# A change to a kernel

A Trainium2 kernel in raw Bass. Each change is traced through the code before it is run; then its result is given, and at the end why.

## The inputs

From the reference program:

~~~python
D_MODEL = 1024
BATCH = 1
SEQ = 1024
DEPTH = 1
DEC_BATCH = 1
DEC_SEQ = 64
PAST_LEN = 512
CHUNK = 64
D_MIX = D_MODEL
POOL_WINDOWS = (2, 4, 8, 16)
POOL_GROUPS = len(POOL_WINDOWS)
POOL_WIDTH = D_MIX // 2
POOL_GROUP_DIM = POOL_WIDTH // POOL_GROUPS
POOL_HIST = max(POOL_WINDOWS) - 1
SB_WIDTH = D_MIX - POOL_WIDTH
SB_HEAD_DIM = 64
SB_HEADS = SB_WIDTH // SB_HEAD_DIM
QBLOCK = 128
N_GROUPS = 4
EXPERTS_PER_GROUP = 4
N_EXPERTS = N_GROUPS * EXPERTS_PER_GROUP
TOP_K = 2
D_EXPERT = D_MODEL // 4
ALPHA = (2 * DEPTH) ** 0.25
BETA = (8 * DEPTH) ** -0.25
LN_EPS = 1e-5
kernel_name = "hybrid_pool_stickbreak_hmoe_stream_step"
_drawn_inputs = setup_inputs
def setup_inputs(seed: int = 0) -> dict:
    key = jax.random.key(seed)
    ks = jax.random.split(key, 24)
    def nrm(k, shape, scale=1.0):
        return jax.random.normal(k, shape, jnp.float32) * scale
    d = D_MODEL
    col_scale = jnp.concatenate([
        jnp.full((POOL_WIDTH,), BETA, jnp.float32),
        jnp.ones((2 * SB_WIDTH,), jnp.float32),
        jnp.full((SB_WIDTH,), BETA, jnp.float32)])
    return {
        'x_prompt': nrm(ks[0], (BATCH, SEQ, d)),
        'x_sample': nrm(ks[1], (DEC_BATCH, DEC_SEQ, d)),
        'c_prompt': nrm(ks[2], (BATCH, d)),
        'c_sample': nrm(ks[3], (DEC_BATCH, d)),
        'cache_k': nrm(ks[4], (DEPTH, DEC_BATCH, PAST_LEN, SB_HEADS, SB_HEAD_DIM)),
        'cache_v': nrm(ks[5], (DEPTH, DEC_BATCH, PAST_LEN, SB_HEADS, SB_HEAD_DIM), BETA),
        'state_pool': nrm(ks[6], (DEPTH, DEC_BATCH, POOL_HIST, POOL_WIDTH), BETA),
        'w_mod': nrm(ks[7], (DEPTH, d, 6 * d), 0.1 * d ** -0.5),
        'b_mod': nrm(ks[8], (DEPTH, 6 * d), 0.02),
        'w_in': nrm(ks[9], (DEPTH, d, POOL_WIDTH + 3 * SB_WIDTH), d ** -0.5) * col_scale,
        'w_pool': nrm(ks[10], (DEPTH, POOL_GROUPS, POOL_GROUP_DIM, POOL_GROUP_DIM), POOL_GROUP_DIM ** -0.5),
        'pool_scale': 1.0 + nrm(ks[11], (DEPTH, POOL_WIDTH), 0.1),
        'w_out': nrm(ks[12], (DEPTH, D_MIX, d), BETA * D_MIX ** -0.5),
        'ln1_g': 1.0 + nrm(ks[13], (DEPTH, d), 0.05),
        'ln1_b': nrm(ks[14], (DEPTH, d), 0.02),
        'ln2_g': 1.0 + nrm(ks[15], (DEPTH, d), 0.05),
        'ln2_b': nrm(ks[16], (DEPTH, d), 0.02),
        'w_group': nrm(ks[17], (DEPTH, d, N_GROUPS), d ** -0.5),
        'b_group': nrm(ks[18], (DEPTH, N_GROUPS), 0.01),
        'w_router': nrm(ks[19], (DEPTH, d, N_EXPERTS), d ** -0.5),
        'b_router': nrm(ks[20], (DEPTH, N_EXPERTS), 0.01),
        'w_up': nrm(ks[21], (DEPTH, N_EXPERTS, d, 2 * D_EXPERT), d ** -0.5),
        'w_down': nrm(ks[22], (DEPTH, N_EXPERTS, D_EXPERT, d), BETA * D_EXPERT ** -0.5),
    }
def setup_inputs(seed=0):
    import zlib
    import numpy as np
    out = dict(_drawn_inputs(seed))
    spreads = {}
    factors = {'cache_k': 5.884,
     'cache_v': 2.904,
     'state_pool': 3.453,
     'ln2_b': 2.859,
     'b_group': 6.268,
     'b_router': 26.479}
    for name, (base, spread) in spreads.items():
        noise = np.random.default_rng([zlib.crc32(name.encode()), seed]).standard_normal(out[name].shape)
        drawn = base * np.exp(spread * noise) if base else spread * noise
        out[name] = __import__('jax').numpy.asarray(drawn.astype(out[name].dtype))
    for name, factor in factors.items():
        out[name] = (out[name] * factor).astype(out[name].dtype)
    return out
~~~

## The kernel

This version passes the check below. Parts that the changes do not touch are left out, as marked.

~~~python
from contextlib import ExitStack, contextmanager
import concourse.bass as bass
from concourse import mybir
ALU = mybir.AluOpType
ACT = mybir.ActivationFunctionType
AX_X = mybir.AxisListType.X
F32 = mybir.dt.float32
F32R = mybir.dt.float32r
BF16 = mybir.dt.bfloat16
I32 = mybir.dt.int32
P = 128
D = 1024
KC = D // P
SEQ, DEC = 1024, 64
NT = SEQ + DEC
PT = SEQ // P
TILES = PT + 1
# ... lines 18 to 20 left out
NMOD = 6 * D
# ... lines 22 to 24 left out
EPS = 1e-5
ALPHA = 2.0 ** 0.25
# ... lines 27 to 29 left out
NG, EPG, NE = 4, 4, 16
DE = 256
SLOT_TILES = (2 * NT - NE) // P + NE
SLOT_TILES_MIN = -(-2 * NT // P)
# ... lines 34 to 36 left out
def rows(i):
    return P if i < PT else DEC
# ... lines 39 to 50 left out
        self.sem, self.n, self.turns = sem, 0, 0
# ... lines 52 to 59 left out
def turns(eng, count, per):
    before = {t: t.n for t in per}
# ... lines 62 to 69 left out
def build(nc, x_prompt, x_sample, c_prompt, c_sample, cache_k, cache_v, state_pool,
# ... lines 71 to 75 left out
    mod_d = dram("mod_d", [2, NMOD])
    x1_d = dram("x1_d", [NT, D])
    hn2_d = dram("hn2_d", [NT + P, D])
    ff_d = dram("ff_d", [NT + P, D])
    with ExitStack() as outer:
# ... lines 81 to 83 left out
        psum = outer.enter_context(nc.psum_tensor("psum", [P, 8, 512], F32))
        logits = osb("logits", [P, TILES, NLOG])
        mhalf = osb("mhalf", [P, 16])
# ... lines 87 to 97 left out
def block_a(nc, ident, mhalf, psum, proj, utail, mod_d, x_prompt, x_sample, c_prompt, c_sample,
            w_mod, b_mod, w_in, state_pool):
    with ExitStack() as ctx:
        def sb(name, shape, dt=F32):
            return ctx.enter_context(nc.sbuf_tensor(name, shape, dt))
        def sem(name):
            return ctx.enter_context(nc.semaphore(name))
# ... lines 105 to 375 left out
    for order, i in enumerate((PT,) + tuple(range(PT))):
# ... lines 377 to 398 left out
    order = {"S": 0, "N": 1, "M0": 2, "M1": 3, "P": 4, "T0": 5, "T1": 6, "R": 7}
    for u in at:
        at[u].sort(key=lambda x: order[x[0]])
    over = [x for u in sorted(at) if u > UNITS for x in at.pop(u)]
# ... lines 403 to 407 left out
def block_b(nc, ident, mhalf, psum, proj, utail, logits, mod_d, x1_d, hn2_d, x_prompt, x_sample,
# ... lines 409 to 412 left out
    with ExitStack() as ctx:
        def sb(name, shape, dt=F32):
            return ctx.enter_context(nc.sbuf_tensor(name, shape, dt))
        def sem(name):
            return ctx.enter_context(nc.semaphore(name))
# ... lines 418 to 430 left out
        psc, ve, rs = small[:, 0:4], small[:, 4:6], small[:, 6:8]
# ... lines 432 to 463 left out
        wo_hi_ready, wo_split, mix_hi_ready, mix_lo_ready = map(sem, ("wo_hi_ready", "wo_split", "mix_hi_ready", "mix_lo_ready"))
        b_const0, b_const = map(sem, ("b_const0", "b_const"))
        kv_turned, k_copied, v_copied = map(sem, ("kv_turned", "k_copied", "v_copied"))
        k_stored = [sem("k_stored0"), sem("k_stored1")]
        out_stored = sem("out_stored")
        tail_turned, tail_copied = map(sem, ("tail_turned", "tail_copied"))
        pool_mixed, pool_copied = map(sem, ("pool_mixed", "pool_copied"))
        z_done, stay_ready, take_ready, left_ready, a_ready = map(sem, ("z_done", "stay_ready", "take_ready", "left_ready", "a_ready"))
        a_turned, aT_copied, pv_done, att_copied = map(sem, ("a_turned", "aT_copied", "pv_done", "att_copied"))
        mix_done, mix_copied = map(sem, ("mix_done", "mix_copied"))
        xb_loaded, res_ready, b_dve = map(sem, ("xb_loaded", "res_ready", "b_dve"))
        var_ready, rstd_ready = map(sem, ("var_ready", "b_rstd_ready"))
        n1_ready, x1_mid, x1_ready, n2_ready, hn2_mid, hn2_ready = map(sem, ("n1_ready", "x1_mid", "x1_ready", "n2_ready", "hn2_mid", "hn2_ready"))
        x1_stored = [sem("x1_stored0"), sem("x1_stored1")]
        hn2_stored = [sem("hn2_stored0"), sem("hn2_stored1")]
        h_turned, h_copied, logits_done, logits_copied = map(sem, ("h_turned", "h_copied", "logits_done", "logits_copied"))
# ... lines 480 to 483 left out
        zeros_ready, ff_zeroed = map(sem, ("zeros_ready", "ff_zeroed"))
# ... lines 485 to 488 left out
        def _(sp):
            sp.dma_start(kc, cache_k[0, 0].rearrange("(s p) h d -> p s (h d)", p=P)).then_inc(kc_loaded, 16)
            for t in range(TILES):
# ... lines 492 to 497 left out
                if t == 3:
# ... lines 499 to 503 left out
                    sp.dma_start(blog[:, 0:NG], b_group[0].partition_broadcast(P)).then_inc(w_loaded, 16)
                    sp.dma_start(blog[:, NG:NLOG], b_router[0].partition_broadcast(P)).then_inc(w_loaded, 16)
# ... lines 506 to 520 left out
            for j in range(TILES):
# ... lines 522 to 529 left out
                sp.dma_start(x1_d[j * P:j * P + rows(j), :].rearrange("p (k c) -> p k c", c=P), tile_of(j)).then_inc(x1_stored[j % 2], 16)
# ... lines 531 to 540 left out
        def _(pool):
# ... lines 542 to 545 left out
            pool.memset(logits[:, PT, :], 0.0).then_inc(b_const, 1)
# ... lines 547 to 556 left out
            for j in range(TILES):
                r, s = rows(j), j % 2
                pool.wait_ge(var_ready, 2 * j + 1)
                pool.tensor_tensor(rs[:, 0:1], ve[:, 0:1], mhalf[:, 0:1], ALU.pow).then_inc(rstd_ready, 1)
                x = tile_of(j)
                pool.wait_ge(n1_ready, j + 1)
                if j < LATE:
                    pool.tensor_tensor(x, x, by_chunk(l1g)[0:r], ALU.mult).then_inc(x1_mid, 1)
                    pool.wait_ge(x1_mid, j + 1)
                pool.tensor_tensor(x, x, by_chunk(l1b)[0:r], ALU.add).then_inc(x1_ready, 1)
                pool.wait_ge(var_ready, 2 * j + 2)
                pool.tensor_tensor(rs[:, 1:2], ve[:, 1:2], mhalf[:, 0:1], ALU.pow).then_inc(rstd_ready, 1)
# ... lines 569 to 573 left out
                if j < LATE:
                    pool.tensor_tensor(x, x, by_chunk(sc2)[0:r], ALU.mult).then_inc(hn2_mid, 1)
                    pool.wait_ge(hn2_mid, j + 1)
                pool.tensor_tensor(x, x, by_chunk(shift)[0:r], ALU.add).then_inc(hn2_ready, 1)
            pool.wait_ge(ff_zeroed, 48)
        @block.tensor
        def _(pe):
# ... lines 581 to 655 left out
            def mix(j, half):
                r, bank = rows(j), mix_bank(j, half)
# ... lines 658 to 668 left out
            def turn_h(j, half):
                r, bank = rows(j), turn_bank(j, half)
# ... lines 671 to 705 left out
        def _(act):
            for t in range(TILES):
# ... lines 708 to 711 left out
                act.activation(k_st[0:r, s, :], psum[0:r, 2 * s, :], ACT.Copy).then_inc(k_copied, 1)
            act.wait_ge(w_loaded, 16 * 7)
            act.wait_ge(tail_turned, 1)
            for b in range(2):
                act.activation(tail_st[:, b, :], psum[0:HIST, 4 + b, :], ACT.Copy).then_inc(tail_copied, 1)
            act.wait_ge(tail_turned, 2)
            act.activation(k_old, psum[:, 0:4, :], ACT.Copy).then_inc(tail_copied, 1)
# ... lines 719 to 731 left out
            def copy_pool(n):
                g, (t0, w) = n // 3, POOL_PIECES[n % 3]
                act.wait_ge(pool_mixed, n + 1)
                act.activation(proj[:, g, t0:t0 + w], psum[:, 7, 0:w], ACT.Copy, scale=psc[:, g:g + 1]).then_inc(pool_copied, 1)
            def copy_aT(u):
# ... lines 737 to 739 left out
                for h in range(2):
# ... lines 741 to 744 left out
                    act.activation(aT[0:m, s, h, 0:nb, 0:r], src, ACT.Copy).then_inc(aT_copied, 1)
            def mix_high(j):
# ... lines 747 to 752 left out
                act.activation(mixin[j][:, 0, :, 0:r], proj[:, 0:KC, j * P:j * P + r], ACT.Copy).then_inc(mix_hi_ready, 1)
            def copy_h(j, half):
                r = rows(j)
                act.wait_ge(h_turned, 2 * j + half + 1)
# ... lines 757 to 759 left out
                act.activation(hn2T[:, 4 * half:4 * half + 4, 0:r], src, ACT.Copy).then_inc(h_copied, 1)
# ... lines 761 to 775 left out
        def _(dve):
# ... lines 777 to 785 left out
            def weights(u):
# ... lines 787 to 798 left out
                dve.tensor_tensor(take[0:r, s, :, 0:n], take[0:r, s, :, 0:n], left[0:r, :, at + 1:at + 1 + n], ALU.mult).then_inc(a_ready, 1)
# ... lines 800 to 804 left out
            def split_wo(k):
# ... lines 806 to 810 left out
                dve.tensor_tensor(wo_lo[:, k, :], raw, wo_hi[:, k, :].bitcast(F32), ALU.subtract).then_inc(wo_split, 1)
            def mix_low(j):
                r = rows(j)
                dve.wait_ge(mix_hi_ready, j + 1)
                dve.tensor_tensor(mixin[j][:, 1, :, 0:r], proj[:, 0:KC, j * P:j * P + r], mixin[j][:, 0, :, 0:r].bitcast(F32),
                                  ALU.subtract).then_inc(mix_lo_ready, 1)
            def copy_mix(j, half):
                r = rows(j)
                dve.wait_ge(mix_done, 2 * j + half + 1)
# ... lines 820 to 824 left out
                dve.tensor_tensor(tile_of(j)[:, 4 * half:4 * half + 4, :], by_chunk(psum[0:r, mix_bank(j, half), :]), by_chunk(gate),
                                  ALU.mult).then_inc(mix_copied, 1)
            def moments(j, which):
# ... lines 828 to 832 left out
                dve.tensor_scalar(ve[0:r, which:which + 1], mv1[0:r, which, 1:2], EPS, None, ALU.add).then_inc(var_ready, 1)
            def residual(j):
# ... lines 835 to 837 left out
                dve.scalar_tensor_tensor(out=x, in0=by_chunk(xb)[0:r], scalar=ALPHA, in1=x, op0=ALU.mult, op1=ALU.add).then_inc(res_ready, 1)
# ... lines 839 to 858 left out
            def copy_logits(j):
                r = rows(j)
                dve.wait_ge(logits_done, j + 1)
                dve.tensor_tensor(logits[0:r, j, :], psum[0:r, 7, 0:NLOG], blog[0:r, :], ALU.add).then_inc(logits_copied, 1)
# ... lines 863 to 877 left out
def block_c(nc, ident, mhalf, psum, logits, mod_d, x1_d, hn2_d, ff_d, w_up, w_down, ln2_g, ln2_b,
            y_prompt, y_sample):
    with ExitStack() as ctx:
        def sb(name, shape, dt=F32):
            return ctx.enter_context(nc.sbuf_tensor(name, shape, dt))
        def sem(name):
            return ctx.enter_context(nc.semaphore(name))
# ... lines 885 to 887 left out
        TC = SLOT_TILES + 4
        UP, DN = KC * 2 * DE, 2 * D
        WE = UP + DN
        we_rows, we_hi = one_room(nc, ctx, [P, NW * WE], ("we_rows", F32), ("we_hi", F32R))
        we_raw, we_lo = one_room(nc, ctx, [P, NW * WE], ("we_raw", F32), ("we_lo", F32R))
        xg = sb("xg", [P, 2, D])
# ... lines 894 to 908 left out
        sel = [sb("sel1", [P, TILES, NE]), sb("sel2", [P, TILES, NE])]
        el = sb("el", [P, TILES, EPG])
        tmp4 = sb("tmp4", [P, TILES, EPG])
        l1, l2 = sb("l1", [P, TILES, 1]), sb("l2", [P, TILES, 1])
        best = sb("best", [P, TILES, 1])
# ... lines 914 to 922 stand in the diff
        base = sb("base", [P, NE])
        sv = sb("sv", [P, TILES, NE])
        slotf = sb("slotf", [P, TILES, 2])
# ... lines 926 to 934 left out
        ont_rows, ont = one_room(nc, ctx, [P, TILES, 2, 3, TC], ("ont_rows", F32), ("ont", F32R))
# ... lines 936 to 947 left out
        cumi = sb("cumi", [P, NE], I32)
        ntile = sb("ntile", [P, 1], I32)
        ids = sb("ids", [P, TC], I32)
        idst = sb("idst", [P, 2], I32)
        idsy = sb("idsy", [P, 2], I32)
        spare = sb("spare", [P, P])
        spare_row = sb("spare_row", [P, 1])
        tokpos = sb("tokpos", [P, TILES, 2])
        sums = sb("sums", [P, TILES])
# ... lines 957 to 963 stand in the diff
        assert room == WE
        x1_room = we_raw[:, room:room + WE]
        row_room = we_rows[:, room:room + WE]
# ... lines 967 to 974 stand in the diff
        up_loaded = [[sem(f"up_loaded{s}_{half}") for half in range(2)] for s in range(NW)]
        down_loaded = [sem(f"down_loaded{s}") for s in range(NW)]
        first_hi, wh_ready, up_ready, down_ready = map(sem, ("first_hi", "wh_ready", "up_ready", "down_ready"))
        gathered = [sem("gathered0"), sem("gathered1")]
        idst_ready, idsy_ready = map(sem, ("idst_ready", "idsy_ready"))
        minus_ready, x_turned, xh_copied, x_lowed, x_ready = map(sem, ("minus_ready", "x_turned", "xh_copied", "x_lowed", "x_ready"))
        up_done, au_copied, act_mid, act_ready = map(sem, ("up_done", "au_copied", "act_mid", "act_ready"))
        act_turned, ah_copied, at_lowed, at_ready = map(sem, ("act_turned", "ah_copied", "at_lowed", "at_ready"))
        down_done, y_copied, scattered, ff_complete = map(sem, ("down_done", "y_copied", "scattered", "ff_complete"))
# ... lines 984 to 992 stand in the diff
            return ap.broadcast_to(list(ap.shape[:-1]) + [n])
        block = ctx.enter_context(nc.Block())
        @block.sync
        def _(sp):
            def tiles_to(e):
                return sp.value_load(cumi[0:1, e:e + 1], min_val=1, max_val=SLOT_TILES + 1)
            def load(e):
                s, at = e % NW, e % NW * WE
                up = w_up[0, e].rearrange("(k p) n -> p k n", p=P)
# ... lines 1002 to 1007 left out
                for half in range(2):
                    a, b = at + half * UP // 2, at + (half + 1) * UP // 2
                    sp.dma_start(we_raw[:, a:b].rearrange("p (k n) -> p k n", k=KC // 2),
                                 up[:, half * KC // 2:(half + 1) * KC // 2, :]).then_inc(up_loaded[s][half], 16)
                if last is not None:
# ... lines 1013 to 1016 left out
            sp.wait_ge(tables_ready, 1)
            for e in range(NW, NE):
                load(e)
# ... lines 1020 to 1031 stand in the diff
            for j in range(TILES):
                dst = y_prompt[0, j * P:(j + 1) * P, :] if j < PT else y_sample[0]
                sp.wait_ge(finished, j + 1)
                sp.dma_start(dst, x1[j][0:rows(j)]).then_inc(out_stored2, 16)
            sp.wait_ge(out_stored2, 16 * TILES)
        @block.vector
        def _(dve):
            step = Tally(r_dve)
            def then(ins):
# ... lines 1041 to 1047 stand in the diff
                then(dve.tensor_tensor(tmp4[:, :, :], tmp4[:, :, :], prio[:, None, :].broadcast_to([P, TILES, 4]), ALU.mult))
                then(dve.tensor_reduce(best[:, :, :].rearrange("p t a -> p (t a)"), tmp4[:, :, :], AX_X, ALU.max))
                then(dve.tensor_tensor(dst, tmp4[:, :, :], wide(best[:, :, :], 4), ALU.is_equal))
            pick(goh[:, :, :], G, gmax)
            dve.tensor_tensor(gsh[:, :, :], G, wide(gmax[:, :, :], NG), ALU.subtract).then_inc(r_shift, 1)
            sel4 = sel[0][:, :, :].rearrange("p t (g e) -> p t g e", g=NG)
            then(dve.tensor_tensor(sel4, logits[:, :, NG:NLOG].rearrange("p t (g e) -> p t g e", g=NG),
                                   goh[:, :, :, None].broadcast_to([P, TILES, NG, EPG]), ALU.mult))
            then(dve.tensor_reduce(el[:, :, :], sel[0][:, :, :].rearrange("p t (g e) -> p t e g", g=NG), AX_X, ALU.add))
            pick(oh[0][:, :, :], el[:, :, :], l1)
            then(dve.scalar_tensor_tensor(out=el[:, :, :], in0=oh[0][:, :, :], scalar=-3.0e38, in1=el[:, :, :],
                                          op0=ALU.mult, op1=ALU.add))
            pick(oh[1][:, :, :], el[:, :, :], l2)
            for c in range(2):
                dve.tensor_tensor(e12[c][:, :, :].rearrange("p t (g e) -> p t g e", g=NG),
                                  goh[:, :, :, None].broadcast_to([P, TILES, NG, EPG]),
                                  oh[c][:, :, None, :].broadcast_to([P, TILES, NG, EPG]), ALU.mult).then_inc(r_dve, 1)
# ... lines 1065 to 1069 left out
            dve.tensor_tensor(both[:, :, :], e12[0][:, :, :], e12[1][:, :, :], ALU.add).then_inc(r_both, 1)
# ... lines 1071 to 1106 left out
            then(dve.tensor_tensor(cmp, cum[:, None, :].broadcast_to([P, TC, NE]),
                                   tiota[:, :, None].broadcast_to([P, TC, NE]), ALU.is_le))
            then(dve.tensor_reduce(texpf[:, :], cmp, AX_X, ALU.add))
            dve.tensor_scalar(cumi[:, :], cum[:, :], 1.0, None, ALU.add)
            then(dve.tensor_scalar(texp[:, :], texpf[:, :], float(NE - 1), None, ALU.min))
            dve.wait_ge(r_counts, 2)
            dve.tensor_scalar(ids[:, :], psum[:, 6, 0:TC], spare_row[:, 0:1], None, ALU.add).then_inc(ids_ready, 1)
            then(dve.tensor_scalar(tq[:, :], texp[:, :], 11.0, None, ALU.mult))
            then(dve.tensor_scalar(tq[:, :], tq[:, :], 5, None, ALU.logical_shift_right))
            then(dve.tensor_copy(tqf[:, :], tq[:, :]))
            then(dve.scalar_tensor_tensor(out=tqf[:, :], in0=tqf[:, :], scalar=-float(NW), in1=texp[:, :], op0=ALU.mult, op1=ALU.add))
            then(dve.memset(tpack[:, 0:1], 0.0))
            then(dve.scalar_tensor_tensor(out=tpack[:, 1:TC + 1], in0=tqf[:, :], scalar=16.0, in1=texp[:, :], op0=ALU.mult, op1=ALU.add))
# ... lines 1120 to 1126 stand in the diff
                s, turn = e % NW, e // NW
                parts = ((0, UP // 2, up_loaded[s][0], up_ready), (UP // 2, UP, up_loaded[s][1], up_ready), (UP, WE, down_loaded[s], down_ready))
                for n, (lo, hi, loaded, ready) in enumerate(parts):
                    a, b = s * WE + lo, s * WE + hi
# ... lines 1131 to 1135 left out
                        dve.tensor_copy(we_hi[:, a:b], raw).then_inc(wh_ready, 1)
                        dve.wait_ge(wh_ready, (e - FIRST) * 3 + (n + 1))
                    dve.tensor_tensor(we_lo[:, a:b], raw, we_hi[:, a:b].bitcast(F32), ALU.subtract).then_inc(ready, 1)
            def add_up(j):
# ... lines 1140 to 1148 stand in the diff
                dve.wait_ge(d_sum, j + 1)
                dve.tensor_scalar(mean32[0:r, j:j + 1], sums[0:r, j:j + 1], -1.0 / (32 * D), None, ALU.mult).then_inc(d_mean, 1)
                dve.tensor_scalar(mean[0:r, j:j + 1], sums[0:r, j:j + 1], -1.0 / D, None, ALU.mult).then_inc(d_mean, 1)
            def gain(j):
# ... lines 1153 to 1161 stand in the diff
                if j >= 1:
                    gain(j - 1)
# ... lines 1164 to 1171 stand in the diff
            pool.iota(tiota[:, :], [[1, TC]], base=0, channel_multiplier=0, allow_small_or_imprecise_dtypes=True).then_inc(r_const, 1)
            pool.iota(ciota[:, :], [[1, P]], base=0, channel_multiplier=0, allow_small_or_imprecise_dtypes=True).then_inc(r_const, 1)
# ... lines 1174 to 1180 stand in the diff
            def fetch(t, s, turned, named):
                if turned is not None:
# ... lines 1183 to 1196 stand in the diff
                pool.wait_ge(au_copied, t + 1)
                pool.tensor_tensor(sg[:, :], au[:, 0:DE], sg[:, :], ALU.mult).then_inc(act_mid, 1)
                if turned is not None:
                    pool.wait_ge(act_turned, turned)
                pool.wait_ge(act_mid, t + 1)
                pool.tensor_tensor(actv[:, :], sg[:, :], au[:, DE:2 * DE], ALU.mult).then_inc(act_ready, 1)
            fetch(0, 0, None, 1)
            fetch(1, 1, None, 2)
            fetch(2, 0, 1, 3)
            fetch(3, 1, 2, 4)
# ... lines 1207 to 1232 stand in the diff
                pool.tensor_tensor(x1[j][0:r], x1[j][0:r], l2b[0:r], ALU.add).then_inc(finished, 1)
            power(0)
            for j in range(1, TILES):
# ... lines 1236 to 1239 left out
        def _(act):
            act.activation(minus[:, :], ident[:, :], ACT.Copy, scale=-1.0).then_inc(minus_ready, 1)
# ... lines 1242 to 1245 left out
            for e in range(FIRST):
                for n, (lo, hi, loaded) in enumerate(((0, UP // 2, up_loaded[e][0]), (UP // 2, UP, up_loaded[e][1]), (UP, WE, down_loaded[e]))):
                    a, b = e * WE + lo, e * WE + hi
                    act.wait_ge(loaded, 16)
                    act.activation(we_hi[:, a:b], we_raw[:, a:b], ACT.Copy).then_inc(first_hi, 1)
            def high_x(t, s):
                act.wait_ge(x_turned, t + 1)
                src = psum[:, 0:2, :].rearrange("p b (k c) -> p (b k) c", c=P)
                act.activation(x_hi[:, s, :, :], src, ACT.Copy).then_inc(xh_copied, 1)
            def low_x(t, s):
                act.wait_ge(x_lowed, t + 1)
                src = psum[:, 0:2, :].rearrange("p b (k c) -> p (b k) c", c=P)
                act.activation(x_lo[:, s, :, :], src, ACT.Copy).then_inc(x_ready, 1)
            def high_act(t):
                act.wait_ge(act_turned, t + 1)
                src = psum[:, 3, 0:2 * P].rearrange("p (k c) -> p k c", c=P)
                act.activation(at_hi[:, :, :], src, ACT.Copy).then_inc(ah_copied, 1)
            def low_act(t):
                act.wait_ge(at_lowed, t + 1)
                src = psum[:, 3, 0:2 * P].rearrange("p (k c) -> p k c", c=P)
                act.activation(at_lo[:, :, :], src, ACT.Copy).then_inc(at_ready, 1)
            def swish(t, free):
                act.wait_ge(up_done, t + 2)
                if free is not None:
                    act.wait_ge(act_ready, free)
                act.activation(sg[:, :], psum[:, 2, 0:DE], ACT.Sigmoid)
                act.activation(au[:, :], psum[:, 2, :], ACT.Copy).then_inc(au_copied, 1)
            def copy_y(t, s, free):
                gate = gslot[:, t:t + 1] if isinstance(t, int) else gslot[:, bass.ds(t, 1)]
                act.wait_ge(down_done, t + 2)
                if free is not None:
                    act.wait_ge(scattered, free)
                act.activation(yst[:, s, :], psum[:, 4:6, :].rearrange("p b n -> p (b n)"), ACT.Copy,
                               scale=gate).then_inc(y_copied, 1)
            act.wait_ge(ids_ready, 2)
            high_x(0, 0)
            low_x(0, 0)
            high_x(1, 1)
            low_x(1, 1)
            swish(0, None)
            high_x(2, 0)
            low_x(2, 0)
            high_act(0)
# ... lines 1289 to 1296 stand in the diff
                    low_x(t + 1, 1 - s)
                    high_act(t - 1)
# ... lines 1299 to 1307 stand in the diff
                act.activation(ff[j][0:r], x1[j][0:r], ACT.Square, bias=mean32[0:r, j:j + 1], scale=1.0 / 32,
                               accum_out=var[0:r, j:j + 1]).then_inc(d_var, 1)
            def normalise(j):
                r = rows(j)
                act.wait_ge(gained, j + 1)
                act.wait_ge(d_rstd, j + 1)
                act.activation(x1[j][0:r], x1[j][0:r], ACT.Copy, scale=rs[0:r, j:j + 1]).then_inc(normed, 1)
            spread(0)
            for j in range(1, TILES):
                spread(j)
                normalise(j - 1)
            normalise(TILES - 1)
        @block.tensor
        def _(pe):
# ... lines 1322 to 1328 stand in the diff
                      skip_group_check=True)
            for t in range(PT):
                n = PT - t
                mm = pe.matmul(psum[:, 6, (t + 1) * NE:TILES * NE], ones[:, :], both[:, t:t + 1, :].broadcast_to([P, n, NE]),
                               start=False, stop=(t == PT - 1), skip_group_check=True)
            mm.then_inc(r_counts, 1)
            for t in range(TILES):
                r = rows(t)
                pe.wait_ge(oneh_ready, 1)
                for c in range(2):
                    mm = pe.matmul(psum[:, 6, 0:3 * TC], onp[0:r, t, c, :], ont[0:r, t, c, :, :].rearrange("p n t -> p (n t)"), start=(t == 0 and c == 0),
                                   stop=(t == PT and c == 1))
            mm.then_inc(r_counts, 1)
            pe.wait_ge(tables_ready, 1)
            pe.wait_ge(minus_ready, 1)
            def turn_x(t, s, count, copied):
                pe.wait_ge(gathered[s], count)
                if copied is not None:
                    pe.wait_ge(x_ready, copied)
                for k in range(KC):
                    mm = pe.matmul(psum[:, k // 4, (k % 4) * P:(k % 4 + 1) * P], xg[:, s, k * P:(k + 1) * P], ident[:, :],
                                   start=(k % 4 == 0), stop=(k % 4 == 3), is_transpose=True, skip_group_check=True)
                mm.then_inc(x_turned, 1)
            def lower_x(t, s):
                pe.wait_ge(xh_copied, t + 1)
                for half in range(2):
                    mm = pe.matmul(psum[:, half, :], minus[:, :], x_hi[:, s, 4 * half:4 * half + 4, :].rearrange("p k c -> p (k c)"),
                                   start=False, stop=True, skip_group_check=True)
                mm.then_inc(x_lowed, 1)
            def turn_act(t, copied):
                pe.wait_ge(act_ready, t + 1)
                if copied is not None:
                    pe.wait_ge(at_ready, copied)
                for k in range(2):
                    mm = pe.matmul(psum[:, 3, k * P:(k + 1) * P], actv[:, k * P:(k + 1) * P], ident[:, :],
                                   start=(k == 0), stop=(k == 1), is_transpose=True, skip_group_check=True)
                mm.then_inc(act_turned, 1)
            def lower_act(t):
                pe.wait_ge(ah_copied, t + 1)
                pe.matmul(psum[:, 3, 0:2 * P], minus[:, :], at_hi[:, :, :].rearrange("p k c -> p (k c)"),
                          start=False, stop=True, skip_group_check=True).then_inc(at_lowed, 1)
            def places(t):
                both = pe.value_load(tab[0:1, bass.ds(t, 1)], min_val=0, max_val=4095)
                return [(v & 15, nc.s_assert_within(pe.snap(((v >> 4) & 3) * WE), 0, (NW - 1) * WE,
                                                    skip_runtime_bounds_check_because=MADE_SO)) for v in (both & 63, both >> 6)]
            def up(t, s, place, copied, between):
                e, at = place
                pe.wait_ge(x_ready, t + 1)
                if copied is not None:
                    pe.wait_ge(au_copied, copied)
                for k in range(KC):
                    if k % (KC // 2) == 0:
                        pe.wait_ge(up_ready, e * 2 + (1 + k // (KC // 2)))
                    for x, w in ((x_hi, we_hi), (x_hi, we_lo), (x_lo, we_hi)):
                        mm = pe.matmul(psum[:, 2, :], x[:, s, k, :], w[:, bass.ds(at + k * 2 * DE, 2 * DE)],
                                       start=(k == 0 and x is x_hi and w is we_hi), stop=(k == KC - 1 and x is x_lo))
                    if k == KC - 1:
                        mm.then_inc(up_done, 1)
                    between(k)
            def down(t, place, copied):
                e, at = place
                pe.wait_ge(at_ready, t + 1)
                pe.wait_ge(down_ready, e + 1)
                if copied is not None:
                    pe.wait_ge(y_copied, copied)
                for k in range(2):
                    for x, w in ((at_hi, we_hi), (at_hi, we_lo), (at_lo, we_hi)):
                        for half in range(2):
                            mm = pe.matmul(psum[:, 4 + half, :], x[:, k, :], w[:, bass.ds(at + (UP + k * D + half * 512), 512)],
                                           start=(k == 0 and x is at_hi and w is we_hi), stop=(k == 1 and x is at_lo))
                mm.then_inc(down_done, 1)
# ... lines 1400 to 1402 left out
            def step1(k):
                if k == 2:
                    lower_x(2, 0)
                elif k == 3:
                    turn_act(0, None)
                elif k == 5:
                    lower_act(0)
            turn_x(0, 0, 16, None)
            lower_x(0, 0)
            turn_x(1, 1, 16, 1)
            first, second = places(1)
            up(0, 0, first, None, step0)
# ... lines 1415 to 1438 stand in the diff
_OUTS = [(1, SEQ, D), (1, DEC, D), (1, 1, SEQ, HEADS, DH), (1, 1, SEQ, HEADS, DH), (1, 1, HIST, 512),
         (1, 1, DEC, HEADS, DH), (1, 1, DEC, HEADS, DH), (1, 1, HIST, 512)]
def kernel(**inputs):
# ... lines 1442 to 1455 left out
~~~

## The check

Each version is built for the chip and then run in the instruction-level simulator with its race detector on. The run must end, and the outputs must be finite and agree with the reference within bounds. A version can fail by a data race, a semaphore race, a deadlock, NaN or inf, wrong values, a read of memory that it has not written, or a refusal by the build. The simulator fills memory that was never written with NaN and refuses most reads of bytes that still belong to an earlier tile.

## Change 1, to the kernel above

~~~diff
--- before.py
+++ after.py
@@ -914,9 +914,10 @@
         gates = sb("gates", [P, TILES, 2])
         oh = [sb("oh1", [P, TILES, EPG]), sb("oh2", [P, TILES, EPG])]
         e12 = [sb("e1", [P, TILES, NE]), sb("e2", [P, TILES, NE])]
-        both = sb("both", [P, TILES, NE])
-        tri = sb("tri", [P, P])
-        ones = sb("ones", [P, P])
+        both = sb("both", [P, TILES, NE], BF16)
+        tri = sb("tri", [P, P], BF16)
+        ones = sb("ones", [P, P], BF16)
+        one_row = sb("one_row", [1, P])
         needf = sb("needf", [P, NE])
         needi = sb("needi", [P, NE], I32)
         cum = sb("cum", [P, NE])
@@ -957,7 +958,6 @@
         mean32 = sb("mean32", [P, TILES])
         mean = sb("mean", [P, TILES])
         var = sb("var", [P, TILES])
-        vare = sb("vare", [P, TILES])
         rs = sb("rs2", [P, TILES])
         last_slot = NE - 3
         room = last_slot % NW * WE
@@ -967,8 +967,12 @@
         ff_room = we_raw[:, 2 * WE:3 * WE]
         ff_more = we_rows[:, 2 * WE:3 * WE]
         x1 = [x1_room[:, n * D:(n + 1) * D] for n in range(6)] + [row_room[:, n * D:(n + 1) * D] for n in range(3, 6)]
-        g2p, l2g, l2b = [row_room[:, n * D:(n + 1) * D] for n in range(3)]
-        g2s = ont_rows[:, :, :, :, :].rearrange("p a b c d -> p (a b c d)")[:, 0:D]
+        g2p_row, l2g_row, l2b_row = [row_room[0:1, n * D:(n + 1) * D] for n in range(3)]
+        g2s_row = ont_rows[:, :, :, :, :].rearrange("p a b c d -> p (a b c d)")[0:1, 0:D]
+        l2b, g2s = xg[:, 0, :], xg[:, 1, :]
+        def pair(bank):
+            return psum[:, bank:bank + 2, :].rearrange("p b n -> p (b n)")
+        l2g, g2p, y_room = pair(0), pair(6), [pair(2), pair(4)]
         ff = [ff_room[:, n * D:(n + 1) * D] for n in range(6)] + [ff_more[:, n * D:(n + 1) * D] for n in range(3)]
         r_const, r_dve, r_exp, r_shift, r_both, r_counts = map(sem, ("r_const", "r_dve", "r_exp", "r_shift", "r_both", "r_counts"))
         oneh_ready, tables_ready, ids_ready = map(sem, ("oneh_ready", "tables_ready", "ids_ready"))
@@ -984,9 +988,9 @@
         FF_GROUPS = ((0, 1), (1, 3), (3, 6), (6, TILES))
         ff_in = [sem(f"ff_in{n}") for n in range(len(FF_GROUPS))]
         ff_group = [n for n, (lo, hi) in enumerate(FF_GROUPS) for _ in range(lo, hi)]
-        rest_in, out_stored2, spare_zeroed = map(sem, ("rest_in", "out_stored2", "spare_zeroed"))
-        fetch_cleared, scatter_cleared = map(sem, ("fetch_cleared", "scatter_cleared"))
-        REST = 16 * (4 + TILES)
+        rows2_in, x1_in, out_stored2 = map(sem, ("rows2_in", "x1_in", "out_stored2"))
+        row_spread, row_kept = map(sem, ("row_spread", "row_kept"))
+        rows_cleared = sem("rows_cleared")
         scaled, d_sum, d_mean, d_var, d_vare, d_rstd, gained, normed, finished = map(
             sem, ("scaled", "d_sum", "d_mean", "d_var", "d_vare", "d_rstd", "gained", "normed", "finished"))
         def wide(ap, n):
@@ -1020,12 +1024,13 @@
             sp.wait_ge(down_ready, last_slot + 1)
             sp.wait_ge(down_done, tiles_to(last_slot))
             sp.wait_ge(r_counts, 2)
-            sp.dma_start(g2p, mod_d[0, 5 * D:6 * D].partition_broadcast(P)).then_inc(rest_in, 16)
-            sp.dma_start(g2s, mod_d[1, 5 * D:6 * D].partition_broadcast(P)).then_inc(rest_in, 16)
-            sp.dma_start(l2g, ln2_g[0].partition_broadcast(P)).then_inc(rest_in, 16)
-            sp.dma_start(l2b, ln2_b[0].partition_broadcast(P)).then_inc(rest_in, 16)
+            sp.dma_start(l2g_row, ln2_g[0:1, :]).then_inc(rows2_in, 16)
+            sp.dma_start(l2b_row, ln2_b[0:1, :]).then_inc(rows2_in, 16)
+            sp.dma_start(g2p_row, mod_d[0:1, 5 * D:6 * D]).then_inc(rows2_in, 16)
+            sp.dma_start(g2s_row, mod_d[1:2, 5 * D:6 * D]).then_inc(rows2_in, 16)
             for j in range(TILES):
-                sp.dma_start(x1[j][0:rows(j)], x1_d[j * P:j * P + rows(j), :]).then_inc(rest_in, 16)
+                sp.dma_start(x1[j][0:rows(j)], x1_d[j * P:j * P + rows(j), :]).then_inc(x1_in, 16)
+            sp.wait_ge(x1_in, 16 * TILES)
             sp.wait_ge(ff_complete, 1)
             for j in range(TILES):
                 sp.dma_start(ff[j][0:rows(j)], ff_d[j * P:j * P + rows(j), :]).then_inc(ff_in[ff_group[j]], 16)
@@ -1041,7 +1046,7 @@
                 step.inc(ins)
                 dve.wait_ge(r_dve, step.n)
             G = logits[:, :, 0:NG]
-            dve.wait_ge(r_const, 5)
+            dve.wait_ge(r_const, 6)
             def pick(dst, v, top):
                 then(dve.tensor_reduce(top[:, :, :].rearrange("p t a -> p (t a)"), v, AX_X, ALU.max))
                 then(dve.tensor_tensor(tmp4[:, :, :], v, wide(top[:, :, :], 4), ALU.is_equal))
@@ -1120,7 +1125,7 @@
             then(dve.scalar_tensor_tensor(out=tab[:, :], in0=tpack[:, 1:TC + 1], scalar=64.0, in1=tpack[:, 0:TC], op0=ALU.mult, op1=ALU.add))
             then(dve.tensor_scalar(ntile[:, :], cum[:, NE - 1:NE], 1.0, None, ALU.add))
             then(dve.tensor_scalar(ntile[:, :], ntile[:, :], 1, None, ALU.logical_shift_right))
-            dve.tensor_scalar(ntile[:, :], ntile[:, :], 1, None, ALU.subtract).then_inc(tables_ready, 1)
+            dve.tensor_scalar(ntile[:, :], ntile[:, :], 2, None, ALU.subtract).then_inc(tables_ready, 1)
             then(dve.tensor_copy(gslot[:, :], psum[:, 6, TC:2 * TC]))
             dve.tensor_tensor(gslot[:, :], psum[:, 6, 2 * TC:3 * TC], gslot[:, :], ALU.add).then_inc(ids_ready, 1)
             for e in range(NE):
@@ -1140,9 +1145,10 @@
                 r = rows(j)
                 lo, hi = FF_GROUPS[ff_group[j]]
                 dve.wait_ge(ff_in[ff_group[j]], 16 * (hi - lo))
-                dve.tensor_tensor(ff[j][0:r], ff[j][0:r], (g2p if j < PT else g2s)[0:r], ALU.mult).then_inc(scaled, 1)
+                y = y_room[j % 2][0:r]
+                dve.tensor_tensor(y, ff[j][0:r], (g2p if j < PT else g2s)[0:r], ALU.mult).then_inc(scaled, 1)
                 dve.wait_ge(scaled, j + 1)
-                dve.scalar_tensor_tensor(out=x1[j][0:r], in0=x1[j][0:r], scalar=ALPHA, in1=ff[j][0:r],
+                dve.scalar_tensor_tensor(out=x1[j][0:r], in0=x1[j][0:r], scalar=ALPHA, in1=y,
                                          op0=ALU.mult, op1=ALU.add, accum_out=sums[0:r, j:j + 1]).then_inc(d_sum, 1)
             def centre(j):
                 r = rows(j)
@@ -1153,9 +1159,12 @@
                 r = rows(j)
                 dve.wait_ge(d_mean, 2 * j + 2)
                 dve.wait_ge(d_var, j + 1)
+                dve.tensor_scalar(var[0:r, j:j + 1], var[0:r, j:j + 1], EPS, None, ALU.add).then_inc(d_vare, 1)
                 dve.scalar_tensor_tensor(out=x1[j][0:r], in0=x1[j][0:r], scalar=mean[0:r, j:j + 1], in1=l2g[0:r],
                                          op0=ALU.add, op1=ALU.mult).then_inc(gained, 1)
-            dve.wait_ge(rest_in, REST)
+            dve.wait_ge(x1_in, 16 * TILES)
+            dve.wait_ge(row_spread, 4)
+            dve.wait_ge(row_kept, 2)
             for j in range(TILES):
                 add_up(j)
                 centre(j)
@@ -1164,8 +1173,8 @@
             gain(TILES - 1)
         @block.gpsimd
         def _(pool):
-            pool.memset(spare[:, :], 0.0).then_inc(spare_zeroed, 1)
-            pool.wait_ge(spare_zeroed, 1)
+            pool.memset(spare[:, :], 0.0).then_inc(r_const, 1)
+            pool.wait_ge(r_const, 1)
             pool.dma_start(ff_d[NT:NT + P, :].rearrange("p (k n) -> p k n", n=P),
                            spare[:, None, :].broadcast_to([P, KC, P])).then_inc(scattered, 16)
             pool.iota(spare_row[:, :], [[0, 1]], base=NT, channel_multiplier=1, allow_small_or_imprecise_dtypes=True).then_inc(r_const, 1)
@@ -1174,7 +1183,8 @@
             pool.iota(tokid[:, :], [[P, TILES]], base=-NT, channel_multiplier=1, allow_small_or_imprecise_dtypes=True).then_inc(r_const, 1)
             pool.iota(prio[:, :], [[-1, 4]], base=4, channel_multiplier=0, allow_small_or_imprecise_dtypes=True).then_inc(r_const, 1)
             pool.memset(ones[:, :], 1.0).then_inc(r_const, 1)
-            pool.wait_ge(r_const, 6)
+            pool.memset(one_row[:, :], 1.0).then_inc(r_const, 1)
+            pool.wait_ge(r_const, 8)
             pool.affine_select(out=tri[:, :], in_=ones[:, :], compare_op=ALU.is_gt, fill=0.0, base=0,
                                pattern=[[1, P]], channel_multiplier=-1).then_inc(r_const, 1)
             pool.wait_ge(ids_ready, 1)
@@ -1183,14 +1193,14 @@
                     pool.wait_ge(x_turned, turned)
                 pool.tensor_copy(idst[:, s:s + 1], ids[:, bass.ds(t, 1)]).then_inc(idst_ready, 1)
                 pool.wait_ge(idst_ready, named)
-                pool.sem_inc(fetch_cleared, 1)
+                pool.sem_inc(rows_cleared, 1)
                 pool.indirect_dma_start(xg[:, s, :], None, hn2_d, bass.IndirectOffsetOnAxis(idst[:, s:s + 1], 0)).then_inc(gathered[s], 16)
             def scatter(t, s, done):
+                pool.tensor_copy(idsy[:, s:s + 1], ids[:, bass.ds(t, 1)]).then_inc(idsy_ready, 1)
                 pool.wait_ge(scattered, done)
-                pool.tensor_copy(idsy[:, s:s + 1], ids[:, bass.ds(t, 1)]).then_inc(idsy_ready, 1)
                 pool.wait_ge(y_copied, t + 1)
                 pool.wait_ge(idsy_ready, t + 1)
-                pool.sem_inc(scatter_cleared, 1)
+                pool.sem_inc(rows_cleared, 1)
                 pool.indirect_dma_start(ff_d, bass.IndirectOffsetOnAxis(idsy[:, s:s + 1], 0), yst[:, s, :], None,
                                         compute_op=ALU.add).then_inc(scattered, 16)
             def gate_act(t, turned):
@@ -1207,26 +1217,28 @@
             gate_act(0, None)
             fetch(4, 0, 3, 5)
             gate_act(1, 1)
-            more = pool.value_load(ntile[0:1, 0:1], min_val=SLOT_TILES_MIN // 2, max_val=SLOT_TILES // 2 - 1)
-            with pool.Fori(1, more + 1) as i:
+            less = pool.value_load(ntile[0:1, 0:1], min_val=SLOT_TILES_MIN // 2 - 1, max_val=SLOT_TILES // 2 - 2)
+            with pool.Fori(1, less + 1) as i:
                 for s in range(2):
                     t = i * 2 + s
                     fetch(t + 3, 1 - s, t + 2, t + 4)
                     scatter(t - 2, s, i * 32 + 16 * s - 16)
                     gate_act(t, t)
-            scatter(more * 2, 0, more * 32 + 16)
-            scatter(more * 2 + 1, 1, more * 32 + 32)
-            pool.wait_ge(gathered[0], more * 16 + 48)
-            pool.wait_ge(gathered[1], more * 16 + 32)
-            pool.wait_ge(scattered, more * 32 + 48)
+            for s in range(2):
+                t = less * 2 + 2 + s
+                scatter(t - 2, s, less * 32 + 16 + 16 * s)
+                gate_act(t, t)
+            scatter(less * 2 + 2, 0, less * 32 + 48)
+            scatter(less * 2 + 3, 1, less * 32 + 64)
+            pool.wait_ge(gathered[0], less * 16 + 48)
+            pool.wait_ge(gathered[1], less * 16 + 32)
+            pool.wait_ge(scattered, less * 32 + 80)
             pool.sem_inc(ff_complete, 1)
-            pool.wait_ge(rest_in, REST)
+            pool.wait_ge(row_kept, 1)
             def power(j):
                 r = rows(j)
-                pool.wait_ge(d_var, j + 1)
-                pool.tensor_scalar(vare[0:r, j:j + 1], var[0:r, j:j + 1], EPS, None, ALU.add).then_inc(d_vare, 1)
                 pool.wait_ge(d_vare, j + 1)
-                pool.tensor_tensor(rs[0:r, j:j + 1], vare[0:r, j:j + 1], mhalf[0:r, 0:1], ALU.pow).then_inc(d_rstd, 1)
+                pool.tensor_tensor(rs[0:r, j:j + 1], var[0:r, j:j + 1], mhalf[0:r, 0:1], ALU.pow).then_inc(d_rstd, 1)
             def offset(j):
                 r = rows(j)
                 pool.wait_ge(normed, j + 1)
@@ -1289,8 +1301,8 @@
             low_act(0)
             swish(1, 1)
             copy_y(0, 0, None)
-            more = act.value_load(ntile[0:1, 0:1], min_val=SLOT_TILES_MIN // 2, max_val=SLOT_TILES // 2 - 1)
-            with act.Fori(1, more + 1) as i:
+            less = act.value_load(ntile[0:1, 0:1], min_val=SLOT_TILES_MIN // 2 - 1, max_val=SLOT_TILES // 2 - 2)
+            with act.Fori(1, less + 1) as i:
                 for s in range(2):
                     t = i * 2 + s
                     high_x(t + 1, 1 - s)
@@ -1299,9 +1311,22 @@
                     low_act(t - 1)
                     swish(t, t)
                     copy_y(t - 1, 1 - s, i * 32 + 16 * s - 16)
-            high_act(more * 2 + 1)
-            low_act(more * 2 + 1)
-            copy_y(more * 2 + 1, 1, more * 32 + 16)
+            for s in range(2):
+                t = less * 2 + 2 + s
+                if s == 0:
+                    high_x(t + 1, 1)
+                    low_x(t + 1, 1)
+                high_act(t - 1)
+                low_act(t - 1)
+                swish(t, t)
+                copy_y(t - 1, 1 - s, less * 32 + 16 + 16 * s)
+            high_act(less * 2 + 3)
+            low_act(less * 2 + 3)
+            copy_y(less * 2 + 3, 1, less * 32 + 48)
+            act.wait_ge(row_spread, 2)
+            act.activation(l2b, pair(2), ACT.Copy).then_inc(row_kept, 1)
+            act.wait_ge(row_spread, 4)
+            act.activation(g2s, pair(4), ACT.Copy).then_inc(row_kept, 1)
             def spread(j):
                 r = rows(j)
                 act.wait_ge(d_mean, 2 * j + 1)
@@ -1322,7 +1347,7 @@
             pe.sem_inc(down_done, 1)
             pe.sem_inc(up_done, 1)
             pe.wait_ge(r_both, 1)
-            pe.wait_ge(r_const, 7)
+            pe.wait_ge(r_const, 9)
             for t in range(TILES):
                 pe.matmul(psum[:, 7, 0:NE], ones[:, :], both[:, t, :], start=(t == 0), stop=(t == PT))
             pe.matmul(psum[:, 6, 0:TILES * NE], tri[:, :], both[:, :, :].rearrange("p t e -> p (t e)"), start=True, stop=False,
@@ -1415,24 +1440,42 @@
             turn_x(2, 0, 32, 2)
             up(1, 1, second, 1, step1)
             down(0, first, None)
-            more = pe.value_load(ntile[0:1, 0:1], min_val=SLOT_TILES_MIN // 2, max_val=SLOT_TILES // 2 - 1)
-            with pe.Fori(1, more + 1) as i:
+            less = pe.value_load(ntile[0:1, 0:1], min_val=SLOT_TILES_MIN // 2 - 1, max_val=SLOT_TILES // 2 - 2)
+            def tile(t, s, gathers):
+                def steps(k):
+                    if k == 2 and gathers is not None:
+                        lower_x(t + 1, 1 - s)
+                    elif k == 3:
+                        turn_act(t - 1, t - 1)
+                    elif k == 5:
+                        lower_act(t - 1)
+                if gathers is not None:
+                    turn_x(t + 1, 1 - s, gathers, t + 1)
+                before, this = places(t)
+                up(t, s, this, t, steps)
+                down(t - 1, before, t - 1)
+            with pe.Fori(1, less + 1) as i:
                 for s in range(2):
-                    t = i * 2 + s
-                    def steps(k):
-                        if k == 2:
-                            lower_x(t + 1, 1 - s)
-                        elif k == 3:
-                            turn_act(t - 1, t - 1)
-                        elif k == 5:
-                            lower_act(t - 1)
-                    turn_x(t + 1, 1 - s, i * 16 + 16 * (s + 1), t + 1)
-                    before, this = places(t)
-                    up(t, s, this, t, steps)
-                    down(t - 1, before, t - 1)
-            turn_act(more * 2 + 1, more * 2 + 1)
-            lower_act(more * 2 + 1)
-            down(more * 2 + 1, places(more * 2 + 2)[0], more * 2 + 1)
+                    tile(i * 2 + s, s, i * 16 + 16 * (s + 1))
+            tile(less * 2 + 2, 0, less * 16 + 32)
+            tile(less * 2 + 3, 1, None)
+            def spread(row, banks):
+                for half in range(2):
+                    mm = pe.matmul(banks[:, half * 512:half * 512 + 512], one_row[:, :], row[:, half * 512:half * 512 + 512],
+                                   start=True, stop=True)
+                mm.then_inc(row_spread, 1)
+            pe.wait_ge(rows2_in, 64)
+            pe.wait_ge(x_ready, less * 2 + 4)
+            spread(l2g_row, l2g)
+            turn_act(less * 2 + 3, less * 2 + 3)
+            lower_act(less * 2 + 3)
+            down(less * 2 + 3, places(less * 2 + 4)[0], less * 2 + 3)
+            pe.wait_ge(au_copied, less * 2 + 4)
+            pe.wait_ge(at_ready, less * 2 + 4)
+            spread(l2b_row, pair(2))
+            spread(g2p_row, g2p)
+            pe.wait_ge(y_copied, less * 2 + 4)
+            spread(g2s_row, pair(4))
 _INS = ["x_prompt", "x_sample", "c_prompt", "c_sample", "cache_k", "cache_v", "state_pool",
         "w_mod", "b_mod", "w_in", "w_pool", "pool_scale", "w_out", "ln1_g", "ln1_b", "ln2_g", "ln2_b",
         "w_group", "b_group", "w_router", "b_router", "w_up", "w_down"]
~~~

### Trace

1. The hunks, in order.
 - `both`, `tri` and `ones` become BF16; a new `one_row` [1,128] is added; `vare` goes.
 - `g2p_row`, `l2g_row` and `l2b_row` are one-partition rows in `row_room`, and `g2s_row` is one in `ont_rows`. `l2b, g2s = xg[:, 0, :], xg[:, 1, :]`. `l2g` is banks 0-1, `g2p` banks 6-7, `y_room` banks 2-3 and 4-5.
 - Semaphores `rows2_in`, `x1_in`, `row_spread`, `row_kept`, `rows_cleared` replace `rest_in` and others.
 - SP loads four rows, then x1, and waits `x1_in`.
 - `r_const` thresholds move to 6, 8 and 9.
 - `ntile` subtracts 2 instead of 1.
 - `add_up` writes PSUM; `gain` adds EPS to `var`.
 - `scatter` writes `idsy` before its wait.
 - Pool, ACT and PE loops run one trip fewer, with two tiles written out after them; PE spreads the rows and ACT copies two of them.

2. BF16 counts. `both` holds 0 or 1 (the two chosen experts differ), and `ones` and `tri` hold 0 and 1. The products are exact and the sums are fp32 in PSUM. Both operands of the printed matmuls are BF16, so dtypes match. Closed.

3. `r_const`. Pool increments: spare memset 1, five iotas to 6, `ones` 7, `one_row` 8, `affine_select` 9. DVE waits 6, which covers every iota; Pool waits 8 before reading `ones`; PE waits 9, covering `tri`, `ones` and `one_row`. Closed.

4. Trip counts. SLOT_TILES = 2160//128 + 16 = 32, SLOT_TILES_MIN = 17, TC = 36. For T=17: (18>>1)-2 = 7, and the lower bound is 17//2-1 = 7. For T=32: 16-2 = 14, and the upper bound is 14. Tiles run are 0..2·less+3, as before with less = more-1. The largest `tab` or `ids` index is 2·14+4 = 32, below 36. Closed.

5. Values in the peeled tiles. Scatter t needs 16(t+1): for t=2·less+s that is 32·less+16+16s, as written; the last two need 32·less+48 and +64; the final wait is 32·less+80 for 2·less+4 scatters plus the zeroing DMA. PE `tile(less*2+2, 0, less*16+32)` turns tile 2·less+3 from slot 1, whose gathers 1,3,..,2·less+3 number less+2. ACT runs `high_x` and `low_x` only for s=0, matching `gathers=None` on PE. `x_ready` ends at 2·less+4, which PE waits before `spread(l2g_row, l2g)`. Closed.

6. Does the early `tensor_copy` into `idsy[:, s]` hit scatter t-2, which reads that slot? Scatter t-1 already passed `pool.wait_ge(scattered, done)` with done = 16t, which means scatters 0..t-2 have completed. Closed by that wait.

7. Does PE waiting `rows2_in` 64 before the last `down` deadlock? SP first waits `down_done` for `tiles_to(13)`. Provided experts 14 and 15 have at least one tile each (1088 tokens, two picks each, average 136 per expert), cum[13] ≤ 2·less+2, so SP needs down of tile 2·less+1, issued inside `tile(less*2+2, ...)`. PE reaches that before its wait. For these inputs it closes.

8. Banks of the spreads. Banks 0-1 were last read by `low_x` (`x_ready`). Bank 2 was read by `swish` (`au_copied` 2·less+4) and bank 3 by `low_act` (`at_ready`). Banks 4-5 are guarded by `y_copied`. Banks 6-7 were read by DVE before `ids_ready` 2, which ACT awaits before its first tile. DVE starts after `row_spread` 4 and `row_kept` 2, so its y writes follow ACT's copies. Each matmul output is 512 fp32, one bank. Closed.

9. Operands. `add_up` has one PSUM input at most: `g2p` with `ff` in SBUF, then y with x1; `gain` has `l2g` with x1. The Trainium skill's PSUM page allows VectorE one PSUM tensor input. Pool's `offset` reads `l2b` in `xg`, SBUF. `one_row` and the rows are both F32 at partition 0. Closed.

10. The tail semaphores. y of tile j is reused at j+2, after `dve.wait_ge(d_sum, j + 1)` in `centre`. `var` is written by ACT, awaited through `d_var`, changed by DVE, and read by Pool after `d_vare`. Row data: PE waits 64 = 4·16 on `rows2_in`; x1 waits 144. Closed.

11. Who else writes `xg`? Fetches: 0..4 before the loop, then `fetch(t + 3, 1 - s, t + 2, t + 4)`. First trip t=2 fetches tile 5 into slot 1; t=3 fetches 6 into slot 0. In the last trip, t=2·less+1 fetches tile 2·less+4 into slot 0. PE never turns that tile: its last `turn_x` is tile 2·less+3, slot 1. So one surplus gather writes `xg[:, 0, :]`, the whole 128×1024 region that is now `l2b`.
 Completion of that gather is `gathered[0]` = 16·less+48. PE's last slot-0 wait is 16·less+32, for tile 2·less+2. The only wait for 48 is Pool's `pool.wait_ge(gathered[0], less * 16 + 48)`, after all scatters are issued.

12. Does ACT's write `act.activation(l2b, pair(2), ACT.Copy)` follow that wait? ACT waits `row_spread` 2. PE's l2b spread waits `au_copied`, `at_ready` and, through `turn_act`, `act_ready` 2·less+4. Pool's `gate_act(2·less+3)` precedes Pool's wait on `gathered[0]`, so that chain carries only the gather's issue. `ff_complete` comes after Pool's wait, but only SP waits it, and ACT's copy is not behind it.

13. Does another completion stand in? ACT's last `copy_y` waits `scattered` 32·less+48, so scatter 2·less+1, issued after the surplus gather on the Pool queue, has completed. The Trainium skill's DMA page says that all 16 engines post on SWDGE and that a semaphore write lands after earlier writes from that engine, which makes a real overwrite on the chip unlikely. The same page warns that two DMAs through one engine are not ordered and that an author's ordering is the DMA's own completion semaphore. By semaphores, the gather's write and ACT's write to the same bytes have no edge. Whether the detector credits queue order is not shown.

14. Slot 1: the last gather there, 2·less+3, is awaited by PE's `turn_x` with 16·less+32 before any spread, so ACT's `g2s` copy is ordered. Slot 0 stands alone.

15. Weighing. Counts, banks, operands and arithmetic close. The one open place is the surplus gather of tile 2·less+4 into `xg[:, 0, :]` against ACT's copy of `l2b`, with no wait by ACT or PE on `gathered[0]` at 16·less+48. In time the gather should land long before, so values would likely be right, but a detector that goes by completion semaphores should report a write against a write. A data race is forecast, with real doubt because a later scatter's completion may be taken as covering it.

Verdict before the run: it fails with a data race (chance of passing: 42 in 100).

### Result

The version passed the check. It also gave the right result on a Trainium2 chip.

## Why change 1 passed

A near version failed with a data race:

~~~text
RaceCondition: Single-core race (core 0)
READ(ff_d) without proper synchronization with prior op WRITE(ff_d) that updates scattered to 336, but this READ only waited on scattered >= 320. Both are SDMA packets (numbered per (queue, engine) ring, over the whole run, in the order their producers registered them): prior is packet #52 on SWDGE queue 0 (qPoolDynamic) engine 0; current is packet #53 on SWDGE queue 0 (qPoolDynamic) engine 0: same ring (engine 0), but no packet from #52 up to (not including) #53 carries DMB, and a bit on the later packet itself orders nothing before it. Remedy: DMB on the earlier packet (or one between them)  [cut]
[cut]
~~~

From that version to this one (the hunks that bear on the fault; 8 others are left out):

~~~diff
--- before.py
+++ after.py
@@ -1226,5 +1227,5 @@
             for s in range(2):
                 t = less * 2 + 2 + s
-                scatter(t - 2, s, less * 32 + 336 * s - 16)
+                scatter(t - 2, s, less * 32 + 16 + 16 * s)
                 gate_act(t, t)
             scatter(less * 2 + 2, 0, less * 32 + 48)
@@ -1319,5 +1320,5 @@
                 low_act(t - 1)
                 swish(t, t)
-                copy_y(t - 1, 1 - s, less * 32 + 336 * s - 16)
+                copy_y(t - 1, 1 - s, less * 32 + 16 + 16 * s)
             high_act(less * 2 + 3)
             low_act(less * 2 + 3)
~~~

The accumulating scatters could most easily have broken at the loop's exit, where `i` gives way to `less`. With the zeroing DMA worth 16, scatter n raises `scattered` to 16(n+2), so scatter n must wait for 16(n+1). Peeled scatters are 2·less+s, and `scatter(t - 2, s, less * 32 + 16 + 16 * s)` waits exactly that.

The near version had `less * 32 + 336 * s - 16`. The message's numbers fit less = 10. The last loop scatter, number 19, waited 320 and raises the count to 336. The first peeled one, number 20, waited only 304, so the highest value seen was 320 where 336 was needed. Its read of `ff_d` could precede the write of scatter 19. The message adds that one ring gives no order between a write and a later read without DMB. The DMA page says the same of two DMAs through one engine and warns that an accumulate can lose another's write.

The near `copy_y` constant was short by 32 as well, leaving `yst` slot 1 unguarded. At s = 1 both waits ask 640, while 400 is the total ever reached, so a hang stood behind the race (not run).

The rule comes from the page and the message: a DMA that reads what an earlier DMA wrote needs a wait for the earlier one's full completion count, or for one that covers it.

The trace in hindsight. Step 13 went wrong, and step 15 built on it. It held that the surplus gather into `xg[:, 0, :]` and `act.activation(l2b, pair(2), ACT.Copy)` have no edge. Yet it had already named the edge. ACT passes `copy_y(less * 2 + 3, 1, less * 32 + 48)` before that copy, and 48 covers scatter 2·less+1, issued on Pool after the gather. The DMA page says that all 16 engines post a SWDGE completion and that each post lands after every earlier write from that engine. The full count therefore covers the gather's write.

The step set against this the warning about two DMAs that follow each other with no semaphore between, which does not concern an ACT write behind a full count. It assumed that only `gathered[0]` counts. Step 12 made the same slip in saying that its chain "carries only the gather's issue": before `gate_act(2·less+3)` Pool has passed the wait of scatter 2·less+1 for `scattered` 32·less+32, the full count of scatter 2·less, which was also issued after the gather. That the detector credits this same chain is likely; the passing run names no pair.

Step 5 was right and closed the place where the near version failed. The other counts also stand on recount.

To carry over. When a loop's last trips are written out, recompute each wait from what earlier DMAs have added. When a later SWDGE DMA's full count is awaited, ask whether its strongly ordered increments already cover an earlier DMA's write before calling it unordered.
